# A change to a kernel

A Trainium2 kernel in raw Bass. Each change is traced through the code before it is run; then its result is given, and at the end why.

## The inputs

From the reference program:

~~~python
D_MODEL = 1024
BATCH = 1
SEQ = 512
DEPTH = 2
GRID_W = 64
CTX_LEN = 256
EPS = 1e-6
N_MOD = 6
FNET_GROUPS = 4
FNET_GROUP_DIM = 128
FNET_WIDTH = FNET_GROUPS * FNET_GROUP_DIM
SSD_HEADS = 16
SSD_HEAD_DIM = 64
SSD_INNER = SSD_HEADS * SSD_HEAD_DIM
SSD_GROUPS = 4
SSD_STATE = 128
SSD_CONV = 5
SSD_CHUNK = 128
SSD_CONV_DIM = SSD_INNER + 2 * SSD_GROUPS * SSD_STATE
EVEN_IN = FNET_WIDTH + SSD_INNER + SSD_CONV_DIM + 2 * SSD_HEADS
EVEN_OUT = FNET_WIDTH + SSD_INNER
MLA_HEADS = 16
MLA_NOPE = 64
MLA_ROPE = 32
MLA_QK = MLA_NOPE + MLA_ROPE
MLA_V = 64
MLA_Q_LORA = 384
MLA_KV_LORA = 256
ODD_IN = MLA_Q_LORA + MLA_KV_LORA + MLA_ROPE
ROPE_THETA = 10000.0
Q_BLOCK = 128
PEER_HEADS = 8
PEER_KEYS = 128
PEER_EXPERTS = PEER_KEYS * PEER_KEYS
PEER_QDIM = 256
PEER_TOPK = 16
PEER_TOKEN_BLOCK = 128
kernel_name = "hybrid_fnet_ssd_mla_peer_dit_block"
~~~

The reference program's inputs, by name, type and shape:

~~~text
x: float32 [1, 512, 1024]
c: float32 [1, 1024]
ctx: float32 [1, 256, 1024]
c_ctx: float32 [1024]
l0_w_ada: float32 [1024, 6144]
l0_b_ada: float32 [6144]
l0_norm1: float32 [1024]
l0_w_in: float32 [1024, 3616]
l0_conv_w: float32 [5, 2048]
l0_conv_b: float32 [2048]
l0_dt_bias: float32 [2, 16]
l0_a_log: float32 [2, 16]
l0_d_skip: float32 [2, 16]
l0_ssd_norm: float32 [1024]
l0_w_out: float32 [1536, 1024]
l0_norm2: float32 [1024]
l0_peer_wq: float32 [1024, 2048]
l0_peer_keys: float32 [8, 2, 128, 128]
l0_peer_u: float32 [16384, 1024]
l0_peer_v: float32 [16384, 1024]
l1_w_ada: float32 [1024, 6144]
l1_b_ada: float32 [6144]
l1_norm1: float32 [1024]
l1_w_dqkv: float32 [1024, 672]
l1_q_a_norm: float32 [384]
l1_kv_a_norm: float32 [256]
l1_w_uq: float32 [384, 1536]
l1_w_ukv: float32 [256, 2048]
l1_q_norm: float32 [96]
l1_k_norm: float32 [96]
l1_w_o: float32 [1024, 1024]
l1_norm2: float32 [1024]
l1_peer_wq: float32 [1024, 2048]
l1_peer_keys: float32 [8, 2, 128, 128]
l1_peer_u: float32 [16384, 1024]
l1_peer_v: float32 [16384, 1024]
~~~

## The kernel

This version passes the check below. Parts that the changes do not touch are left out, as marked.

~~~python
from contextlib import ExitStack
import concourse.bass as bass
from concourse import mybir
F32 = mybir.dt.float32
U32 = mybir.dt.uint32
ALU = mybir.AluOpType
ACT = mybir.ActivationFunctionType
AX_X = mybir.AxisListType.X
P = 128
D = 1024
KD = D // P
LAT, CTX = 512, 256
TL, TC = LAT // P, CTX // P
TT = TL + TC
# ... lines 15 to 20 left out
SG, SN = 4, 128
HG = HEADS // SG
# ... lines 23 to 31 left out
PH, PK, PQ, TOPK = 8, 128, 256, 16
# ... lines 33 to 41 left out
RO = XO + TT * D
# ... lines 43 to 47 left out
def up(sig, n=1):
    sig["total"] += n
    return n
def at(sig, n):
    return sig["base"] + n
def signal(core, name):
    if name not in core["signals"]:
        core["signals"][name] = {"sem": core["ctx"].enter_context(core["nc"].semaphore(name)),
                                 "base": 0, "total": 0}
    return core["signals"][name]
# ... lines 58 to 60 left out
def view(core, start, *shape):
    n = 1
    for s in shape:
        n *= s
    v = core["sb"][:, start:start + n]
    if len(shape) == 2:
        v = v.rearrange("p (a b) -> p a b", b=shape[1])
    if len(shape) == 3:
        v = v.rearrange("p (a b c) -> p a b c", b=shape[1], c=shape[2])
    return v
# ... lines 71 to 74 left out
def ring_plan(core, chunks, slots=3):
# ... lines 76 to 84 left out
def load_constants(core, d):
    nc = core["nc"]
    loaded = signal(core, "constants_loaded")
    silu_done = signal(core, "cond_silu_done")
    cond = view(core, S_COND, KD, 2)
    with nc.Block() as block:
        @block.sync
        def _(sp):
            sp.dma_start(view(core, 0, C_WORDS), d["const"]).then_inc(loaded["sem"], up(loaded, 16))
            sp.dma_start(view(core, S_COND, KD * 2), d["cond"]).then_inc(loaded["sem"], up(loaded, 16))
            sp.dma_start(view(core, S_NORM, 4 * KD), d["norms"]).then_inc(loaded["sem"], up(loaded, 16))
            sp.dma_start(view(core, XO, TL, D),
                         d["x"].rearrange("(t p) n -> p t n", p=P)).then_inc(loaded["sem"], up(loaded, 16))
            sp.dma_start(view(core, XO + TL * D, TC, D),
                         d["ctx"].rearrange("(t p) n -> p t n", p=P)).then_inc(loaded["sem"], up(loaded, 16))
            sp.wait_ge(loaded["sem"], at(loaded, 80))
        @block.scalar
        def _(act):
            act.wait_ge(loaded["sem"], at(loaded, 80))
            act.activation(cond, cond, ACT.Silu).then_inc(silu_done["sem"], up(silu_done))
    close(core)
def ada_stage(core, d, layer):
# ... lines 107 to 119 left out
    st = signal(core, "gates_stored")
    w = d[f"l{layer}_w_ada"].rearrange("(k p) n -> p k n", p=P)
    with nc.Block() as block:
        @block.sync
        def _(sp):
            sp.dma_start(bias, d[f"l{layer}_b_ada"].to_broadcast([2, 6 * D])).then_inc(b_in["sem"], up(b_in, 16))
            for c, (s, sig, _v) in enumerate(plan):
                if c >= 3:
                    sp.wait_ge(mm["sem"], at(mm, c - 2))
                sp.dma_start(view(core, RO + s * SLOT, KD, 512),
                             w[:, :, c * 512:(c + 1) * 512]).then_inc(sig["sem"], up(sig, 16))
            sp.wait_ge(add["sem"], at(add, N))
            for kind, start in ((0, 2 * D), (1, 5 * D)):
                sp.dma_start(d["gates"][layer, kind], row[:, start:start + D]).then_inc(st["sem"], up(st, 16))
            sp.wait_ge(st["sem"], at(st, 32))
        @block.tensor
        def _(pe):
            for c, (s, sig, v) in enumerate(plan):
                pe.wait_ge(sig["sem"], v)
                if c >= 4:
                    pe.wait_ge(add["sem"], at(add, c - 3))
# ... lines 141 to 144 left out
                i.then_inc(mm["sem"], up(mm))
            pe.wait_ge(add["sem"], at(add, N))
# ... lines 147 to 151 left out
            i.then_inc(tr["sem"], up(tr))
        @block.vector
        def _(dve):
            dve.wait_ge(b_in["sem"], at(b_in, 16))
            for c in range(N):
                dve.wait_ge(mm["sem"], at(mm, c + 1))
                dve.tensor_tensor(row[:, c * 512:(c + 1) * 512], core["ps"][0:2, c % 4, :],
                                  bias[:, c * 512:(c + 1) * 512], ALU.add).then_inc(add["sem"], up(add))
            dve.wait_ge(tr["sem"], at(tr, 1))
            dve.tensor_copy(cols.rearrange("p a b -> p (a b)"),
                            core["ps"][:, 4, 0:8 * KD]).then_inc(own["sem"], up(own))
            dve.wait_ge(own["sem"], own["total"])
            for n in range(2):
                c2 = cols[:, 2 * n, :].rearrange("p (k c) -> p k c", c=2)
                dve.scalar_tensor_tensor(out=c2, in0=c2, scalar=1.0, in1=bcast(norms[:, n, :], 2),
                                         op0=ALU.add, op1=ALU.mult).then_inc(own["sem"], up(own))
    close(core)
def norm_stage(core, layer, which, tiles, h2=None):
# ... lines 170 to 179 left out
    root = signal(core, "norm_root_done")
    own = signal(core, "norm_rows_ready")
    tr = signal(core, "norm_rows_turned")
    cola = signal(core, "norm_low_columns_out")
# ... lines 184 to 190 stand in the diff
                if t:
                    act.wait_ge(sq["sem"], sq["total"])
                act.activation(squares, x[:, t, :], ACT.Square,
                               accum_out=ss[:, t:t + 1]).then_inc(sq["sem"], up(sq))
            act.wait_ge(own["sem"], at(own, 1))
            act.activation(rstd[:, 0:tiles], ss[:, 0:tiles], ACT.Sqrt).then_inc(root["sem"], up(root))
            for t in range(tiles):
                c = 0 if t < TL else 1
                act.wait_ge(tr["sem"], at(tr, t + 1))
# ... lines 200 to 203 left out
                i.then_inc(cola["sem"], up(cola))
        @block.vector
        def _(dve):
            dve.wait_ge(sq["sem"], at(sq, tiles))
            dve.tensor_scalar(ss[:, 0:tiles], ss[:, 0:tiles], 1.0 / D, EPS, ALU.mult,
                              ALU.add).then_inc(own["sem"], up(own))
            dve.wait_ge(root["sem"], at(root, 1))
            dve.reciprocal(rstd[:, 0:tiles], rstd[:, 0:tiles]).then_inc(own["sem"], up(own))
            dve.wait_ge(own["sem"], own["total"])
            for t in range(tiles + 2):
                if t < tiles:
                    if t >= 2:
                        dve.wait_ge(tr["sem"], at(tr, t - 1))
                    dve.tensor_scalar(xn[:, t % 2, :], x[:, t, :], rstd[:, t:t + 1], None,
                                      ALU.mult).then_inc(own["sem"], up(own))
                if 1 <= t <= tiles:
                    u = t - 1
                    c = 0 if u < TL else 1
                    dve.wait_ge(tr["sem"], at(tr, u + 1))
# ... lines 223 to 227 left out
                    i.then_inc(colv["sem"], up(colv))
                if t >= 2 and h2 is not None:
                    u = t - 2
                    dve.wait_ge(back["sem"], at(back, u + 1))
                    dve.tensor_copy(h2[:, u, :], pair(core, 4 + 2 * (u % 2))).then_inc(out["sem"], up(out))
        @block.tensor
        def _(pe):
            for t in range(tiles + 1):
                if t < tiles:
                    pe.wait_ge(own["sem"], at(own, t + 3))
                    if t >= 2:
                        pe.wait_ge(cola["sem"], at(cola, t - 1))
                        pe.wait_ge(colv["sem"], at(colv, t - 1))
# ... lines 241 to 243 left out
                    i.then_inc(tr["sem"], up(tr))
                if t >= 1 and h2 is not None:
                    u = t - 1
                    pe.wait_ge(cola["sem"], at(cola, u + 1))
                    pe.wait_ge(colv["sem"], at(colv, u + 1))
                    if u >= 2:
                        pe.wait_ge(out["sem"], at(out, u - 1))
# ... lines 251 to 253 left out
                    i.then_inc(back["sem"], up(back))
# ... lines 255 to 264 left out
def project_stage(core, d):
# ... lines 266 to 293 left out
    with nc.Block() as block:
        @block.sync
        def _(sp):
            sp.dma_start(view(core, S_CW, 96), d["conv"]).then_inc(taps_in["sem"], up(taps_in, 16))
            for c, (s, sig, _v) in enumerate(plan):
                if c >= 2:
                    q = c - 2
                    n = 4 * (q + 1) if q < 5 else NU + 6 * (q - 4)
                    sp.wait_ge(mm["sem"], at(mm, n))
                sp.dma_start(view(core, RO + s * SLOT, KD, 512)[:, :, 0:widths[c]],
                             w[:, :, starts[c]:starts[c] + widths[c]]).then_inc(sig["sem"], up(sig, 16))
        @block.gpsimd
        def _(pool):
            for b in range(2):
                pool.memset(pad[b], 0.0).then_inc(zero["sem"], up(zero))
        @block.tensor
        def _(pe):
            def turn(u):
                v = u - NF
                pe.wait_ge(si["sem"], at(si, v + 1))
                if v >= 2:
                    pe.wait_ge(rw["sem"], at(rw, v - 1))
# ... lines 316 to 319 left out
                i.then_inc(tr["sem"], up(tr))
            for u in range(NU):
                s, sig, v = plan[u // 4]
                if u % 4 == 0:
                    pe.wait_ge(sig["sem"], v)
                if u >= 2:
                    pe.wait_ge(ev["sem"], at(ev, u - 1))
# ... lines 327 to 332 left out
                i.then_inc(mm["sem"], up(mm))
# ... lines 334 to 336 left out
            for c in range(5, 8):
                s, sig, v = plan[c]
                pe.wait_ge(sig["sem"], v)
                wt = view(core, RO + s * SLOT, KD, 512)
                for t in range(TT):
                    pe.wait_ge(ev["sem"], at(ev, NU + n - 3 if n >= 4 else NU))
# ... lines 343 to 345 left out
                    i.then_inc(mm["sem"], up(mm))
# ... lines 347 to 351 left out
                act.wait_ge(cv["sem"], at(cv, TAPS * (v + 1)))
                if v < 8:
                    if v >= 2:
                        act.wait_ge(tr["sem"], at(tr, v - 1))
# ... lines 356 to 360 left out
                               ACT.Silu).then_inc(si["sem"], up(si))
            act.wait_ge(zero["sem"], at(zero, 2))
            for u in range(NU):
                act.wait_ge(mm["sem"], at(mm, u + 1))
                o = pair(core, 2 * (u % 2))
                if u < NF:
                    act.activation(ft[:, u, :], o[:, 0:TOK], ACT.Copy).then_inc(ev["sem"], up(ev))
# ... lines 368 to 370 left out
                    act.wait_ge(cv["sem"], at(cv, TAPS * (v - 1)))
                act.activation(pad[v % 2][:, 2:2 + LAT], o[:, 0:LAT], ACT.Copy)
                act.activation(pad[v % 2][:, CO + 2:CO + 2 + CTX], o[:, LAT:TOK],
                               ACT.Copy).then_inc(ev["sem"], up(ev))
# ... lines 375 to 378 left out
                act.wait_ge(mm["sem"], at(mm, NU + n + 1))
# ... lines 380 to 383 left out
                                   ACT.Silu).then_inc(ev["sem"], up(ev))
                else:
                    act.activation(dtr[:, t, :], core["ps"][:, n % 4, 0:2 * HEADS],
                                   ACT.Copy).then_inc(ev["sem"], up(ev))
        @block.vector
        def _(dve):
            W = SEG - 4
            def rows(v):
                dve.wait_ge(tr["sem"], at(tr, v + 1))
                o = (xs[:, :, v * P:(v + 1) * P] if v < 8 else br[:, :, (v - 8) * P:(v - 7) * P])
                dve.tensor_copy(o, pair(core, 4 + 2 * (v % 2))[:, 0:TOK].rearrange(
                    "p (t n) -> p t n", n=P)).then_inc(rw["sem"], up(rw))
            dve.wait_ge(taps_in["sem"], at(taps_in, 16))
            for v in range(NU - NF):
                dve.wait_ge(ev["sem"], at(ev, NF + v + 1))
                if v >= 2:
                    dve.wait_ge(si["sem"], at(si, v - 1))
                a = acc[v % 2]
                dve.tensor_scalar(a[:, 0:W], pad[v % 2][:, 0:W], cw[:, v, 0:1], cb[:, v:v + 1],
                                  ALU.mult, ALU.add).then_inc(cv["sem"], up(cv))
                for j in range(1, TAPS):
                    dve.wait_ge(cv["sem"], cv["total"])
                    dve.scalar_tensor_tensor(out=a[:, 0:W], in0=pad[v % 2][:, j:j + W],
                                             scalar=cw[:, v, j:j + 1], in1=a[:, 0:W],
                                             op0=ALU.mult, op1=ALU.add).then_inc(cv["sem"], up(cv))
# ... lines 409 to 411 left out
def fourier_stage(core, d):
# ... lines 413 to 424 left out
    with nc.Block() as block:
        @block.sync
        def _(sp):
            sp.dma_start(cl, d["dft_lat"].rearrange("(t p) n -> p t n", p=P)).then_inc(tab["sem"], up(tab, 16))
            sp.dma_start(cc, d["dft_ctx"].rearrange("(t p) n -> p t n", p=P)).then_inc(tab["sem"], up(tab, 16))
        @block.tensor
        def _(pe):
            for n in range(N):
                if n >= 4:
                    pe.wait_ge(ev["sem"], at(ev, n - 3))
# ... lines 435 to 438 left out
                i.then_inc(mm["sem"], up(mm))
            pe.wait_ge(tab["sem"], at(tab, 32))
            pe.wait_ge(ev["sem"], at(ev, N))
            for n in range(2 * GROUPS):
                g = n // 2
                tiles, first, tb, L = ((TL, 0, cl, LAT), (TC, TL, cc, CTX))[n % 2]
                if n >= 4:
                    pe.wait_ge(po["sem"], at(po, n - 3))
# ... lines 447 to 452 left out
                i.then_inc(pm["sem"], up(pm))
        @block.vector
        def _(dve):
            for n in range(N):
                dve.wait_ge(mm["sem"], at(mm, n + 1))
                dve.tensor_copy(uv[:, n // 2, (n % 2) * 512:(n % 2 + 1) * 512],
                                core["ps"][:, n % 4, :]).then_inc(ev["sem"], up(ev))
            for n in range(2 * GROUPS):
                dve.wait_ge(pm["sem"], at(pm, n + 1))
                a, L = ((0, LAT), (LAT, CTX))[n % 2]
                dve.tensor_copy(ft[:, n // 2, a:a + L], core["ps"][:, 4 + n % 4, 0:L]).then_inc(po["sem"], up(po))
    close(core)
def ssd_stage(core, d):
# ... lines 466 to 477 left out
    rows = view(core, RO + 5376, 5, 32)
    W = TT * 2 * HEADS
    DT, DTA, ACS, EAC, NAC, TOE, CD, T0, T1 = (view(core, RO + 5536 + i * W, TT, 2 * HEADS) for i in range(9))
    flat = lambda v: v.rearrange("p a b -> p (a b)")
# ... lines 482 to 495 left out
    steps = [(r, t, g) for r in range(2) for t in order[r] for g in range(SG)]
    NS = len(steps)
    with nc.Block() as block:
        @block.sync
        def _(sp):
            sp.dma_start(flat(rows[:, 0:3, :]), d["ssd_rows"].to_broadcast([P, 96])).then_inc(ld["sem"], up(ld, 16))
        @block.scalar
        def _(act):
            act.wait_ge(ld["sem"], at(ld, 16))
            act.activation(rows[:, 3, :], rows[:, 1, :], ACT.Exp).then_inc(ex["sem"], up(ex))
            act.wait_ge(pr["sem"], at(pr, 2))
            act.activation(flat(T1), flat(T1), ACT.Exp).then_inc(ex["sem"], up(ex))
            act.wait_ge(ex["sem"], ex["total"])
            act.activation(flat(T1), flat(T1), ACT.Ln, bias=1.0).then_inc(ex["sem"], up(ex))
            act.wait_ge(pr["sem"], at(pr, 8))
            act.activation(flat(EAC), flat(ACS), ACT.Exp).then_inc(ex["sem"], up(ex))
            act.activation(flat(TOE), flat(TOE), ACT.Exp).then_inc(ex["sem"], up(ex))
            act.activation(flat(CD), flat(CD), ACT.Exp).then_inc(ex["sem"], up(ex))
            for n, (r, t, g) in enumerate(steps):
                act.wait_ge(fr["sem"], at(fr, n + 1))
                if n >= 2:
                    act.wait_ge(mo["sem"], at(mo, n - 1))
# ... lines 518 to 521 left out
                i.then_inc(eo["sem"], up(eo))
        @block.vector
        def _(dve):
            dve.wait_ge(ld["sem"], at(ld, 16))
            dve.tensor_tensor(T0, dtr, rows[:, 0:1, :].to_broadcast([P, TT, 32]),
                              ALU.add).then_inc(pr["sem"], up(pr))
            dve.wait_ge(pr["sem"], pr["total"])
            dve.scalar_tensor_tensor(out=flat(T1), in0=flat(T0), scalar=-1.0, in1=flat(T0),
                                     op0=ALU.mult, op1=ALU.min).then_inc(pr["sem"], up(pr))
            dve.wait_ge(ex["sem"], at(ex, 3))
            dve.scalar_tensor_tensor(out=flat(DT), in0=flat(T0), scalar=0.0, in1=flat(T1),
                                     op0=ALU.max, op1=ALU.add).then_inc(pr["sem"], up(pr))
            dve.wait_ge(pr["sem"], pr["total"])
            dve.scalar_tensor_tensor(out=DTA, in0=DT, scalar=-1.0,
                                     in1=rows[:, 3:4, :].to_broadcast([P, TT, 32]),
                                     op0=ALU.mult, op1=ALU.mult).then_inc(pr["sem"], up(pr))
            dve.wait_ge(sm["sem"], at(sm, 1))
# ... lines 539 to 542 left out
            i.then_inc(pr["sem"], up(pr))
            dve.tensor_copy(flat(CD), core["ps"][:, 2, 0:W]).then_inc(pr["sem"], up(pr))
            dve.wait_ge(pr["sem"], pr["total"])
            dve.tensor_tensor(flat(TOE), flat(CD), flat(ACS), ALU.subtract).then_inc(pr["sem"], up(pr))
            dve.tensor_scalar(flat(NAC), flat(ACS), -1.0, None, ALU.mult).then_inc(pr["sem"], up(pr))
            dve.tensor_tensor(rows[:, 4, 0:16], rows[:, 2, 0:16], rows[:, 2, 16:32],
                              ALU.add).then_inc(pr["sem"], up(pr))
            dve.memset(flat(HS), 0.0).then_inc(pr["sem"], up(pr))
            dve.wait_ge(pr["sem"], pr["total"])
# ... lines 552 to 556 left out
            def mask(n):
# ... lines 558 to 561 left out
                sc = core["ps"][:, 2 + n % 2, 0:P].unsqueeze(1).to_broadcast([P, HG, P])
# ... lines 563 to 589 left out
        def _(pool):
            pool.wait_ge(pr["sem"], at(pr, 3))
            pool.wait_ge(ex["sem"], at(ex, 6))
            for n, (r, t, g) in enumerate(steps):
                c = r * HEADS + g * HG
                per = lambda v: v.rearrange("p (h c) -> p h c", c=HD)
                if n >= 2:
                    pool.wait_ge(bk["sem"], at(bk, n - 1))
                pool.tensor_tensor(per(XD[:, n % 2, :]), per(xs[:, t, g * GW:(g + 1) * GW]),
                                   bcast(DT[:, t, c:c + HG], HD), ALU.mult).then_inc(xo["sem"], up(xo))
                pool.wait_ge(xo["sem"], xo["total"])
                pool.tensor_tensor(per(XE[:, n % 2, :]), per(XD[:, n % 2, :]),
                                   bcast(TOE[:, t, c:c + HG], HD), ALU.mult).then_inc(xo["sem"], up(xo))
# ... lines 603 to 662 left out
        def _(sp):
            sp.dma_start(gain, d["ssd_norm"]).then_inc(ld["sem"], up(ld, 16))
# ... lines 665 to 708 left out
        def _(pe):
            for t in range(TT):
                pe.wait_ge(gt["sem"], at(gt, TT + 3 + t))
                if t >= 2:
                    pe.wait_ge(ca["sem"], at(ca, t - 1))
                    pe.wait_ge(cv["sem"], at(cv, t - 1))
                for k in range(KD):
                    i = pe.transpose(pair(core, 2 * (t % 2))[:, k * P:(k + 1) * P],
                                     y[:, t, k * P:(k + 1) * P], ident(core))
                i.then_inc(tr["sem"], up(tr))
# ... lines 719 to 733 left out
        def _(sp):
            for c in range(2):
                sp.dma_start(wcols(c), w[:, :, c * 512:(c + 1) * 512]).then_inc(ld[c]["sem"], up(ld[c], 16))
            for n in range(2):
                sp.dma_start(gr[:, n, :], core["gates"][layer, 0, n:n + 1, :].to_broadcast([P, D])
                             ).then_inc(gl["sem"], up(gl, 16))
        @block.tensor
        def _(pe):
            n = 0
            for c in range(2):
                pe.wait_ge(ld[c]["sem"], at(ld[c], 16))
                for t in range(tiles):
                    if n >= 4:
                        pe.wait_ge(gd["sem"], at(gd, n - 3))
                    for k in range(K):
                        i = pe.matmul(core["ps"][:, n % 4, :], lhs(k, t), wcols(c)[:, k, :],
                                      start=(k == 0), stop=(k == K - 1))
                    i.then_inc(mm["sem"], up(mm))
                    n += 1
        @block.vector
        def _(dve):
            dve.wait_ge(gl["sem"], at(gl, 32))
            n = 0
            for c in range(2):
                for t in range(tiles):
                    s = slice(c * 512, (c + 1) * 512)
                    dve.wait_ge(mm["sem"], at(mm, n + 1))
                    if n >= 2:
                        dve.wait_ge(ad["sem"], at(ad, n - 1))
                    dve.tensor_tensor(prod[:, n % 2, :], core["ps"][:, n % 4, :],
                                      gr[:, 0 if t < TL else 1, s], ALU.mult).then_inc(gd["sem"], up(gd))
                    dve.wait_ge(gd["sem"], gd["total"])
                    dve.tensor_tensor(x[:, t, s], x[:, t, s], prod[:, n % 2, :],
                                      ALU.add).then_inc(ad["sem"], up(ad))
                    n += 1
# ... lines 769 to 778 left out
def mla_down_stage(core, d):
# ... lines 780 to 794 left out
    st = signal(core, "down_rows_step")
    tr = signal(core, "down_rows_turned")
    co = signal(core, "down_columns_out")
    with nc.Block() as block:
        @block.sync
        def _(sp):
            sp.dma_start(w, d["l1_w_dqkv"].rearrange("(k p) n -> p k n", p=P)).then_inc(ld["sem"], up(ld, 16))
            sp.dma_start(an, d["a_norms"]).then_inc(ld["sem"], up(ld, 16))
        @block.tensor
        def _(pe):
# ... lines 805 to 814 left out
            for t in range(TT):
                pe.wait_ge(st["sem"], at(st, 3 + 2 * t + 2))
# ... lines 817 to 825 left out
        def _(act):
            for t in range(TT):
                act.wait_ge(ev["sem"], at(ev, t + 1))
                for j, (a, b) in enumerate(((0, QL), (QL, QL + KVL))):
                    if t or j:
                        act.wait_ge(qs["sem"], qs["total"])
                    act.activation(sq[:, 0:b - a], dn[:, t, a:b], ACT.Square,
                                   accum_out=ss[:, t, j:j + 1]).then_inc(qs["sem"], up(qs))
            act.wait_ge(st["sem"], at(st, 2))
# ... lines 835 to 846 left out
        def _(dve):
# ... lines 848 to 851 left out
            dve.tensor_scalar(ss[:, :, 0:1], ss[:, :, 0:1], 1.0 / QL, EPS, ALU.mult,
                              ALU.add).then_inc(st["sem"], up(st))
            dve.tensor_scalar(ss[:, :, 1:2], ss[:, :, 1:2], 1.0 / KVL, EPS, ALU.mult,
                              ALU.add).then_inc(st["sem"], up(st))
            dve.wait_ge(qs["sem"], at(qs, 2 * TT + 1))
            dve.reciprocal(rs.rearrange("p a b -> p (a b)"),
                           rs.rearrange("p a b -> p (a b)")).then_inc(st["sem"], up(st))
            dve.wait_ge(st["sem"], st["total"])
            for t in range(TT):
                for j, (a, b) in enumerate(((0, QL), (QL, QL + KVL))):
                    dve.tensor_scalar(dn[:, t, a:b], dn[:, t, a:b], rs[:, t, j:j + 1], None,
                                      ALU.mult).then_inc(st["sem"], up(st))
            dve.wait_ge(ev["sem"], ev["total"])
            dve.tensor_copy(kpe, dn[:, :, QL + KVL:ODD_IN]).then_inc(st["sem"], up(st))
    close(core)
def mla_up_stage(core, d):
# ... lines 868 to 886 left out
    st = signal(core, "up_rows_step")
# ... lines 888 to 903 left out
    with nc.Block() as block:
        @block.sync
        def _(sp):
            sp.dma_start(wkv, d["l1_w_ukv"].rearrange("(k p) n -> p k n", p=P)).then_inc(ld["sem"], up(ld, 16))
            sp.dma_start(wq, d["l1_w_uq"].rearrange("(k p) n -> p k n", p=P)).then_inc(ld["sem"], up(ld, 16))
            sp.dma_start(view(core, S_BASE + 240, 2 * QK),
                         d["qk_norms"].to_broadcast([P, 2 * QK])).then_inc(ld["sem"], up(ld, 16))
            sp.dma_start(view(core, S_BASE + 240 + 2 * QK, 2 * TL * 16), d["rope"]).then_inc(ld["sem"], up(ld, 16))
# ... lines 912 to 937 left out
        def _(act):
# ... lines 939 to 946 left out
            for n, (q, t) in enumerate(items):
# ... lines 948 to 960 left out
                act.wait_ge(st["sem"], at(st, per_item[n][0]))
# ... lines 962 to 966 left out
        def _(dve):
            dve.wait_ge(ld["sem"], at(ld, 64))
            for n, (q, t) in enumerate(items):
# ... lines 970 to 972 left out
                if not q:
                    dve.tensor_copy(row[:, :, NOPE:], kpe[:, t:t + 1, :].to_broadcast([P, MH, ROPE])
                                    ).then_inc(st["sem"], up(st))
                    dve.wait_ge(st["sem"], st["total"])
                dve.wait_ge(ev["sem"], at(ev, 2 * n + 2))
                dve.tensor_tensor(sq, row, row, ALU.mult).then_inc(st["sem"], up(st))
                dve.wait_ge(st["sem"], st["total"])
                dve.tensor_reduce(ss, sq, AX_X, ALU.add).then_inc(st["sem"], up(st))
                dve.wait_ge(st["sem"], st["total"])
                dve.tensor_scalar(ss, ss, 1.0 / QK, EPS, ALU.mult, ALU.add).then_inc(st["sem"], up(st))
                dve.wait_ge(ro["sem"], at(ro, n + 1))
                dve.reciprocal(rs, rs).then_inc(st["sem"], up(st))
                dve.wait_ge(st["sem"], st["total"])
                dve.tensor_tensor(row, row, bcast(rs, QK), ALU.mult).then_inc(st["sem"], up(st))
                dve.wait_ge(st["sem"], st["total"])
                g = gain[:, 0 if q else 1:(0 if q else 1) + 1, :].to_broadcast([P, MH, QK])
                i = dve.tensor_tensor(row, row, g, ALU.mult).then_inc(st["sem"], up(st))
                if t < TL:
                    dve.wait_ge(st["sem"], st["total"])
# ... lines 992 to 994 left out
                    sc = sq.rearrange("p a b -> p (a b)")
                    x1s = sc[:, 0:256].rearrange("p (h c) -> p h c", c=16)
                    x2c = sc[:, 256:512].rearrange("p (h c) -> p h c", c=16)
                    dve.tensor_tensor(rot, x2, s, ALU.mult).then_inc(st["sem"], up(st))
                    dve.tensor_tensor(x1s, x1, s, ALU.mult).then_inc(st["sem"], up(st))
                    dve.tensor_tensor(x2c, x2, c, ALU.mult).then_inc(st["sem"], up(st))
                    dve.wait_ge(st["sem"], st["total"])
                    dve.tensor_tensor(x1, x1, c, ALU.mult).then_inc(st["sem"], up(st))
                    dve.tensor_tensor(x2, x1s, x2c, ALU.add).then_inc(st["sem"], up(st))
                    dve.wait_ge(st["sem"], st["total"])
                    dve.tensor_tensor(x1, x1, rot, ALU.subtract).then_inc(st["sem"], up(st))
                assert st["total"] - st["base"] == per_item[n][1]
                dve.wait_ge(st["sem"], st["total"])
                dve.tensor_copy(rot[:, 0, 0:1], row[:, 0, 0:1]).then_inc(rd["sem"], up(rd))
    close(core)
def attention_stage(core, d):
# ... lines 1011 to 1021 left out
    sc = signal(core, "scores_ready")
# ... lines 1023 to 1031 left out
    with nc.Block() as block:
        @block.tensor
        def _(pe):
            def score(n):
# ... lines 1036 to 1042 left out
                i.then_inc(sc["sem"], up(sc))
# ... lines 1044 to 1069 left out
        def _(dve):
# ... lines 1071 to 1076 left out
            def peak(n):
                b = n % 2
                dve.wait_ge(sc["sem"], at(sc, n + 1))
                if n >= 2:
                    dve.wait_ge(mx["sem"], mx["total"])
                dve.tensor_reduce(top[:, b:b + 1], pair(core, 2 * b)[:, 0:TOK], AX_X,
                                  ALU.max).then_inc(mx["sem"], up(mx))
                dve.wait_ge(mx["sem"], mx["total"])
# ... lines 1085 to 1087 left out
            for n in range(N + 3):
                if n + 1 < N:
                    peak(n + 1)
                if n < N:
# ... lines 1092 to 1094 left out
                    dve.wait_ge(mx["sem"], mx["total"])
# ... lines 1096 to 1114 left out
                    act.activation(pt[:, u % 2, :], pair(core, 4)[:, 0:TOK],
                                   ACT.Copy).then_inc(pc["sem"], up(pc))
    close(core)
H2_O = L0
# ... lines 1119 to 1135 stand in the diff
    n_tok = tiles * P
    parts = [(0, 512)] + ([(512, n_tok)] if n_tok > 512 else [])
    N = 2 * PH
    ky = signal(core, "peer_keys_loaded")
    mm = signal(core, "peer_query_done")
# ... lines 1141 to 1146 stand in the diff
            sp.dma_start(keys, d[f"keys{layer}"]).then_inc(ky["sem"], up(ky, 16))
            for c, (s, sig, _v) in enumerate(plan):
                if c >= 3:
# ... lines 1150 to 1155 stand in the diff
                pe.wait_ge(qe["sem"], at(qe, n + 1))
                if n >= 2:
                    pe.wait_ge(se["sem"], at(se, n - 1))
                for t in range(tiles):
# ... lines 1160 to 1163 left out
            for n in range(N):
                s, sig, v = plan[n // 4]
                if n % 4 == 0:
                    pe.wait_ge(sig["sem"], v)
# ... lines 1168 to 1179 left out
        def _(act):
            for n in range(N):
                act.wait_ge(mm["sem"], at(mm, n + 1))
                if n >= 2:
                    act.wait_ge(sm["sem"], at(sm, n - 1))
                act.activation(qb[:, n % 2, 0:n_tok], pair(core, 2 * (n % 2))[:, 0:n_tok],
                               ACT.Copy).then_inc(qe["sem"], up(qe))
        @block.vector
        def _(dve):
            for n in range(N):
                h, side = divmod(n, 2)
                dve.wait_ge(sm["sem"], at(sm, n + 1))
                o = sc[:, 0:tiles * PH, :].rearrange("p (t h) k -> p t h k", h=PH)
# ... lines 1193 to 1205 stand in the diff
    def take(*shape):
        n = 1
        for s in shape:
            n *= s
        v = view(core, top[0], *shape)
        top[0] += n
        return v
# ... lines 1213 to 1219 stand in the diff
    wheref = take(2, TOPK)
    cand = take(TOPK, TOPK)
    cand2 = take(TOPK, TOPK)
    score = take(TOPK)
    pick = take(TOPK).bitcast(U32)
    halves = take(2, TOPK).bitcast(U32)
    halvesf = take(2, TOPK)
    hot = take(2 * TOPK, TOPK)
    ef = take(2 * TOPK)
    shifted = take(TOPK)
    raised = take(TOPK)
    total = take(2)
    dots = take(TOPK)
    gel = take(TOPK)
    wts = take(TOPK)
    expert = take(2, TOPK).bitcast(U32)
    gate = take(2, TOPK)
    assert top[0] <= WORDS
    iota = view(core, C_IOTA, TOPK)
    flat = lambda v: v.rearrange("p a b -> p (a b)")
    sig = lambda name: signal(core, name)
    g2l = sig("peer_gates_loaded")
    rdy = sig("peer_experts_chosen")
# ... lines 1243 to 1249 stand in the diff
    dot = sig("peer_dots_ready")
    gl = sig("peer_gelu_ready")
    wt = sig("peer_weights_ready")
# ... lines 1253 to 1259 stand in the diff
        @block.sync
        def _(sp):
# ... lines 1262 to 1267 stand in the diff
                for par in range(2):
                    i = ii * 2 + par
                    pool.wait_ge(rdy["sem"], i + at(rdy, 1))
                    for k in range(TOPK):
                        pool.wait_ge(free["sem"], i * TOPK + at(free, k + 1))
                        pool.sem_inc(turn["sem"], 1)
                        pool.indirect_dma_start(slots[:, k % NSLOT, :], None, tbl,
                                                bass.IndirectOffsetOnAxis(ap=expert[:, par, k:k + 1], axis=0)
                                                ).then_inc(land[k % NSLOT]["sem"], 16)
        @block.tensor
        def _(pe):
            pe.sem_inc(free["sem"], NSLOT)
            def head(i, first, last):
                for k in range(TOPK):
                    if k % BATCH == 0:
                        pe.wait_ge(dg["sem"], i * NB + at(dg, NB + k // BATCH + 1))
                    for c in range(2):
                        mm = pe.matmul(core["ps"][:, c, :], diag[:, k % (2 * BATCH), :],
                                       slots[:, k % NSLOT, D + c * 512:D + (c + 1) * 512],
                                       start=(first and k == 0), stop=(last and k == TOPK - 1))
                    mm.then_inc(free["sem"], 1)
            with pe.Fori(0, tiles) as t:
                pe.wait_ge(rd["sem"], t + at(rd, 1))
                head(t * PH, True, False)
                with pe.Fori(1, PH - 1) as hh:
                    head(t * PH + hh, False, False)
                head(t * PH + PH - 1, False, True)
        @block.scalar
        def _(act):
            def softmax(n):
# ... lines 1298 to 1312 stand in the diff
                                             scale=wts[:, k:k + 1])
# ... lines 1314 to 1375 stand in the diff
                                         op1=ALU.add).then_inc(rdy["sem"], 1)
# ... lines 1377 to 1383 stand in the diff
            def weigh(i, par, b):
                s = slice(b * BATCH, (b + 1) * BATCH)
                dve.wait_ge(dg["sem"], i * NB + at(dg, b + 1))
# ... lines 1387 to 1406 stand in the diff
                        weigh(i, par, 2)
                        weigh(i, par, 3)
# ... lines 1409 to 1414 stand in the diff
                dve.wait_ge(xup["sem"], t + at(xup, 1))
# ... lines 1416 to 1427 stand in the diff
    up(dg, NB + steps * NB)
    up(rd, 1 + tiles)
    up(xup, tiles)
    close(core)
def store_stage(core, d):
    nc = core["nc"]
    st = signal(core, "output_stored")
    with nc.Block() as block:
        @block.sync
        def _(sp):
            sp.dma_start(d["out"].rearrange("(t p) n -> p t n", p=P),
                         view(core, XO, TL, D)).then_inc(st["sem"], up(st, 16))
            sp.wait_ge(st["sem"], at(st, 16))
    close(core)
# ... lines 1442 to 1447 stand in the diff
        load_constants(core, d)
        if "ada0" in stages:
            ada_stage(core, d, 0)
            ada_stage(core, d, 1)
# ... lines 1452 to 1463 left out
        if "peer0" in stages:
            norm_stage(core, 0, 1, TT, view(core, H2_O, TT, D))
# ... lines 1466 to 1475 left out
        if "peer1" in stages:
            norm_stage(core, 1, 1, TL, view(core, H2_O, TT, D))
# ... lines 1478 to 1481 left out
def shape_constants():
# ... lines 1483 to 1495 left out
    const[:, C_IOTA:C_IOTA + TOPK] = np.arange(TOPK)
    rows, cols = np.repeat(np.arange(LAT // 64), 64), np.arange(LAT) % 64
    inv = (np.float32(10000.0) ** (-np.arange(0, 16, 2, dtype=np.float32) / np.float32(16))).astype(np.float32)
    ang = np.concatenate([rows[:, None].astype(np.float32) * inv, cols[:, None].astype(np.float32) * inv], 1)
# ... lines 1500 to 1503 left out
def kernel(**inputs):
# ... lines 1505 to 1514 left out
    for i in range(2):
# ... lines 1516 to 1518 left out
        arrays[f"keys{i}"] = a[f"l{i}_peer_keys"].transpose(3, 0, 1, 2).reshape(P, 2 * PH * PK)
# ... lines 1520 to 1528 left out
    arrays["qk_norms"] = np.concatenate([a["l1_q_norm"], a["l1_k_norm"]]).reshape(1, 2 * QK)
    for n in ("l1_w_dqkv", "l1_w_uq", "l1_w_ukv", "l1_w_o"):
        arrays[n] = a[n]
    arrays = {k: np.ascontiguousarray(v) for k, v in arrays.items()}
# ... lines 1533 to 1538 stand in the diff
    return r.results[0]["out"].reshape(1, LAT, D)
~~~

## The check

Each version is built for the chip and then run in the instruction-level simulator with its race detector on. The run must end, and the outputs must be finite and agree with the reference within bounds. A version can fail by a data race, a semaphore race, a deadlock, NaN or inf, wrong values, a read of memory that it has not written, or a refusal by the build. The simulator fills memory that was never written with NaN and refuses most reads of bytes that still belong to an earlier tile.

## Change 1, to the kernel above

~~~diff
--- before.py
+++ after.py
@@ -184,7 +184,16 @@
     colv = signal(core, "norm_high_columns_out")
     back = signal(core, "norm_columns_turned_back")
     out = signal(core, "norm_h2_out")
+    st = signal(core, "norm_h2_stored")
     with nc.Block() as block:
+        @block.sync
+        def _(sp):
+            if h2 is None:
+                return
+            for t in range(tiles):
+                sp.wait_ge(out["sem"], at(out, t + 1))
+                sp.dma_start(core["h2_rows"][t], h2[:, t, :]).then_inc(st["sem"], up(st, 16))
+            sp.wait_ge(st["sem"], st["total"])
         @block.scalar
         def _(act):
             for t in range(tiles):
@@ -1119,17 +1128,17 @@
 SC_O = H2_O + TT * D
 KY_O = SC_O + (TT * PH + 1) * 2 * PK
 Q_O = KY_O + 2 * PH * PK
-NSLOT = 8
+NSLOT = TOPK
 ROWS = 2 * D
 G2_O = RO + NSLOT * ROWS
-W_O = KY_O
+W_O = G2_O + 2 * D
 BATCH = 4
 def peer_score_stage(core, d, layer, tiles):
     nc = core["nc"]
     ht = view(core, HO, KD, TOK)
     keys = view(core, KY_O, 2 * PH, PK)
     qb = view(core, Q_O, 2, TOK)
-    sc = view(core, SC_O, TT * PH + 1, 2 * PK)
+    sc = view(core, SC_O, TT * PH, 2 * PK)
     w = d[f"l{layer}_peer_wq"].rearrange("(k p) n -> p k n", p=P)
     C = PH * PQ // 512
     plan = ring_plan(core, C)
@@ -1141,6 +1150,7 @@
     qe = signal(core, "peer_query_out")
     sm = signal(core, "peer_scores_done")
     se = signal(core, "peer_scores_out")
+    st = signal(core, "peer_scores_stored")
     with nc.Block() as block:
         @block.sync
         def _(sp):
@@ -1150,6 +1160,15 @@
                     sp.wait_ge(mm["sem"], at(mm, 4 * (c - 2)))
                 sp.dma_start(view(core, RO + s * SLOT, KD, 512),
                              w[:, :, c * 512:(c + 1) * 512]).then_inc(sig["sem"], up(sig, 16))
+            rows = core["score_rows"]
+            dst = rows[0:tiles * PH].rearrange("(t h) p k -> p t h k", h=PH)
+            src = sc[:, 0:tiles * PH, :].rearrange("p (t h) k -> p t h k", h=PH)
+            for h in range(PH):
+                sp.wait_ge(se["sem"], at(se, 2 * h + 2))
+                sp.dma_start(dst[:, :, h, :], src[:, :, h, :]).then_inc(st["sem"], up(st, 16))
+            sp.dma_start(rows[tiles * PH:tiles * PH + 2].rearrange("n p k -> p n k"),
+                         sc[:, 0:2, :]).then_inc(st["sem"], up(st, 16))
+            sp.wait_ge(st["sem"], st["total"])
         @block.tensor
         def _(pe):
             def score(n):
@@ -1193,13 +1212,11 @@
                 dve.tensor_copy(o[:, :, h, side * PK:(side + 1) * PK],
                                 pair(core, 4 + 2 * (n % 2))[:, 0:n_tok].rearrange("p (t k) -> p t k", k=PK)
                                 ).then_inc(se["sem"], up(se))
-            dve.memset(sc[:, tiles * PH, :], 0.0).then_inc(se["sem"], up(se))
     close(core)
 def peer_gather_stage(core, d, layer, tiles):
     nc = core["nc"]
     steps = tiles * PH
     x = view(core, XO, TT * D)
-    sc = view(core, SC_O, (TT * PH + 1) * 2 * PK)
     slots = view(core, RO, NSLOT, ROWS)
     g2 = view(core, G2_O, 2 * D)
     top = [W_O]
@@ -1213,7 +1230,7 @@
     h = take(D)
     diag = take(BATCH * 2, P)
     gated = take(D)
-    cur = take(2, PK)
+    ahead = take(4, PK)
     cur2 = take(2, PK)
     best = take(2, TOPK)
     where = take(2, TOPK).bitcast(U32)
@@ -1243,7 +1260,8 @@
     cho = sig("peer_choice_step")
     ctn = sig("peer_choice_turn")
     exd = sig("peer_softmax_raised")
-    hst = sig("peer_row_staged")
+    hst = sig("peer_row_loaded")
+    scl = [sig(f"peer_scores{n}_loaded") for n in range(2)]
     turn = sig("peer_gather_turn")
     free = sig("peer_slot_used")
     land = [sig(f"peer_slot{s}_landed") for s in range(NSLOT)]
@@ -1253,7 +1271,8 @@
     dg = sig("peer_diagonals_ready")
     rd = sig("peer_tile_read")
     xup = sig("peer_tile_added")
-    CH = 27
+    hfree = sig("peer_row_used")
+    CH = 26
     NB = TOPK // BATCH
     tbl = d[f"experts{layer}"]
     with nc.Block() as block:
@@ -1262,6 +1281,22 @@
             for n in range(2):
                 sp.dma_start(g2[:, n * D:(n + 1) * D],
                              core["gates"][layer, 1, n:n + 1, :].to_broadcast([P, D])).then_inc(g2l["sem"], up(g2l, 16))
+            rows = core["score_rows"].rearrange("n p k -> p n k")
+            h2 = core["h2_rows"].rearrange("t p n -> p t n")
+            for n in range(2):
+                sp.dma_start(flat(ahead[:, 2 * n:2 * n + 2, :]), rows[:, n, :]).then_inc(scl[n]["sem"], 16)
+            with sp.Fori(0, tiles) as t:
+                sp.wait_ge(hfree["sem"], t + at(hfree, 1))
+                sp.dma_start(h, h2[:, bass.ds(t, 1), :].rearrange("p a n -> p (a n)")).then_inc(hst["sem"], 16)
+                with sp.Fori(0, PH // 2) as hh:
+                    for n in range(2):
+                        i = t * PH + hh * 2 + n
+                        sp.wait_ge(cho["sem"], i * CH + at(cho, CH))
+                        sp.dma_start(flat(ahead[:, 2 * n:2 * n + 2, :]),
+                                     rows[:, bass.ds(i + 2, 1), :].rearrange("p a k -> p (a k)")
+                                     ).then_inc(scl[n]["sem"], 16)
+            for n in range(2):
+                sp.wait_ge(scl[n]["sem"], at(scl[n], 16 * (steps // 2 + 1)))
         @block.gpsimd
         def _(pool):
             with pool.Fori(0, steps // 2) as ii:
@@ -1298,15 +1333,15 @@
                 act.wait_ge(cho["sem"], n)
                 act.activation(raised, shifted, ACT.Exp, accum_out=total[:, 0:1]).then_inc(exd["sem"], 1)
             act.sem_inc(dg["sem"], NB)
-            softmax(at(cho, 19))
+            softmax(at(cho, 18))
             with act.Fori(0, steps) as i:
                 for b in range(NB):
                     s = slice(b * BATCH, (b + 1) * BATCH)
                     act.wait_ge(dot["sem"], i * TOPK + at(dot, (b + 1) * BATCH))
                     act.activation(gel[:, s], dots[:, s], ACT.Gelu).then_inc(gl["sem"], 1)
                     if b == 1:
-                        softmax(i * CH + at(cho, CH + 19))
-                    act.wait_ge(free["sem"], i * TOPK + at(free, b * BATCH + 4))
+                        softmax(i * CH + at(cho, CH + 18))
+                    act.wait_ge(free["sem"], i * TOPK + at(free, NSLOT - BATCH + b * BATCH))
                     act.wait_ge(wt["sem"], i * NB + at(wt, b + 1))
                     for k in range(b * BATCH, (b + 1) * BATCH):
                         ins = act.activation(diag[:, k % (2 * BATCH), :], ident(core), ACT.Copy,
@@ -1314,62 +1349,61 @@
                     ins.then_inc(dg["sem"], 1)
         @block.vector
         def _(dve):
-            def choose(i, par, first):
-                dve.tensor_scalar(flat(cur), sc[:, bass.ds(i * 2 * PK, 2 * PK)], 1.0, None,
-                                  ALU.mult).then_inc(cho["sem"], 1)
-                dve.wait_ge(cho["sem"], first + 1)
+            def choose(i, par, first, loaded):
+                cur = ahead[:, 2 * par:2 * par + 2, :]
+                dve.wait_ge(scl[par]["sem"], loaded)
                 dve.sem_inc(ctn["sem"], 1)
                 for s in range(2):
                     dve.max(best[:, s, 0:8], cur[:, s, :]).then_inc(cho["sem"], 1)
-                dve.wait_ge(cho["sem"], first + 3)
+                dve.wait_ge(cho["sem"], first + 2)
                 dve.sem_inc(ctn["sem"], 1)
                 for s in range(2):
                     dve.max_index(where[:, s, 0:8], best[:, s, 0:8], cur[:, s, :]).then_inc(cho["sem"], 1)
                     dve.match_replace(cur2[:, s, :], best[:, s, 0:8], cur[:, s, :],
                                       LOWEST).then_inc(cho["sem"], 1)
-                dve.wait_ge(cho["sem"], first + 7)
+                dve.wait_ge(cho["sem"], first + 6)
                 dve.sem_inc(ctn["sem"], 1)
                 for s in range(2):
                     dve.max(best[:, s, 8:16], cur2[:, s, :]).then_inc(cho["sem"], 1)
-                dve.wait_ge(cho["sem"], first + 9)
+                dve.wait_ge(cho["sem"], first + 8)
                 dve.sem_inc(ctn["sem"], 1)
                 for s in range(2):
                     dve.max_index(where[:, s, 8:16], best[:, s, 8:16], cur2[:, s, :]).then_inc(cho["sem"], 1)
                 dve.tensor_tensor(cand, bcast(best[:, 0, :], TOPK),
                                   best[:, 1:2, :].to_broadcast([P, TOPK, TOPK]), ALU.add).then_inc(cho["sem"], 1)
-                dve.wait_ge(cho["sem"], first + 12)
+                dve.wait_ge(cho["sem"], first + 11)
                 dve.sem_inc(ctn["sem"], 1)
                 dve.max(score[:, 0:8], flat(cand)).then_inc(cho["sem"], 1)
                 dve.tensor_copy(flat(wheref), flat(where)).then_inc(cho["sem"], 1)
-                dve.wait_ge(cho["sem"], first + 14)
+                dve.wait_ge(cho["sem"], first + 13)
                 dve.sem_inc(ctn["sem"], 1)
                 dve.max_index(pick[:, 0:8], score[:, 0:8], flat(cand)).then_inc(cho["sem"], 1)
                 dve.match_replace(flat(cand2), score[:, 0:8], flat(cand), LOWEST).then_inc(cho["sem"], 1)
-                dve.wait_ge(cho["sem"], first + 16)
+                dve.wait_ge(cho["sem"], first + 15)
                 dve.sem_inc(ctn["sem"], 1)
                 dve.max(score[:, 8:16], flat(cand2)).then_inc(cho["sem"], 1)
-                dve.wait_ge(cho["sem"], first + 17)
+                dve.wait_ge(cho["sem"], first + 16)
                 dve.sem_inc(ctn["sem"], 1)
                 dve.max_index(pick[:, 8:16], score[:, 8:16], flat(cand2)).then_inc(cho["sem"], 1)
                 dve.tensor_scalar(shifted, score, score[:, 0:1], None, ALU.subtract).then_inc(cho["sem"], 1)
-                dve.wait_ge(cho["sem"], first + 19)
+                dve.wait_ge(cho["sem"], first + 18)
                 dve.tensor_scalar(halves[:, 0, :], pick, 4, None, ALU.logical_shift_right).then_inc(cho["sem"], 1)
                 dve.tensor_scalar(halves[:, 1, :], pick, 15, None, ALU.bitwise_and).then_inc(cho["sem"], 1)
+                dve.wait_ge(cho["sem"], first + 20)
+                dve.tensor_copy(flat(halvesf), flat(halves)).then_inc(cho["sem"], 1)
                 dve.wait_ge(cho["sem"], first + 21)
-                dve.tensor_copy(flat(halvesf), flat(halves)).then_inc(cho["sem"], 1)
-                dve.wait_ge(cho["sem"], first + 22)
                 dve.tensor_tensor(hot, bcast(flat(halvesf), TOPK),
                                   iota.unsqueeze(1).to_broadcast([P, 2 * TOPK, TOPK]),
                                   ALU.is_equal).then_inc(cho["sem"], 1)
-                dve.wait_ge(cho["sem"], first + 23)
+                dve.wait_ge(cho["sem"], first + 22)
                 hot4 = hot.rearrange("p (s k) j -> p s k j", s=2)
                 dve.tensor_tensor(hot4, hot4, wheref.unsqueeze(2).to_broadcast([P, 2, TOPK, TOPK]),
                                   ALU.mult).then_inc(cho["sem"], 1)
-                dve.wait_ge(cho["sem"], first + 24)
+                dve.wait_ge(cho["sem"], first + 23)
                 dve.tensor_reduce(ef, hot, AX_X, ALU.add).then_inc(cho["sem"], 1)
                 dve.wait_ge(exd["sem"], i + at(exd, 1))
                 dve.reciprocal(total[:, 1:2], total[:, 0:1]).then_inc(cho["sem"], 1)
-                dve.wait_ge(cho["sem"], first + 26)
+                dve.wait_ge(cho["sem"], first + 25)
                 dve.tensor_scalar(gate[:, par, :], raised, total[:, 1:2], None, ALU.mult).then_inc(cho["sem"], 1)
                 dve.scalar_tensor_tensor(out=expert[:, par, :], in0=ef[:, 0:TOPK], scalar=float(PK),
                                          in1=ef[:, TOPK:2 * TOPK], op0=ALU.mult,
@@ -1377,7 +1411,7 @@
             def dot_batch(i, b):
                 for k in range(b * BATCH, (b + 1) * BATCH):
                     s = k % NSLOT
-                    dve.wait_ge(land[s]["sem"], i * 32 + at(land[s], 16 * (k // NSLOT + 1)))
+                    dve.wait_ge(land[s]["sem"], i * 16 + at(land[s], 16))
                     u = slots[:, s, 0:D]
                     dve.tensor_tensor_reduce(u, u, h, 1.0, 0.0, ALU.mult, ALU.add,
                                              dots[:, k:k + 1]).then_inc(dot["sem"], 1)
@@ -1387,20 +1421,20 @@
                 dve.wait_ge(gl["sem"], i * NB + at(gl, b + 1))
                 dve.tensor_tensor(wts[:, s], gel[:, s], gate[:, par, s], ALU.mult).then_inc(wt["sem"], 1)
             dve.sem_inc(rd["sem"], 1)
+            dve.sem_inc(hfree["sem"], 1)
             dve.wait_ge(g2l["sem"], at(g2l, 32))
-            choose(0, 0, at(cho, 0))
+            choose(0, 0, at(cho, 0), at(scl[0], 16))
             with dve.Fori(0, tiles) as t:
-                dve.tensor_scalar(h, view(core, H2_O, TT * D)[:, bass.ds(t * D, D)], 1.0, None,
-                                  ALU.mult).then_inc(hst["sem"], 1)
                 with dve.Fori(0, PH // 2) as hh:
                     for par in range(2):
                         i = t * PH + hh * 2 + par
-                        dve.wait_ge(hst["sem"], t + at(hst, 1))
+                        dve.wait_ge(hst["sem"], t * 16 + at(hst, 16))
                         dot_batch(i, 0)
                         dot_batch(i, 1)
                         dve.wait_ge(cho["sem"], i * CH + at(cho, CH))
                         weigh(i, par, 0)
-                        choose(i + 1, 1 - par, i * CH + at(cho, CH))
+                        choose(i + 1, 1 - par, i * CH + at(cho, CH),
+                               (t * (PH // 2) + hh) * 16 + at(scl[1 - par], 16 + 16 * par))
                         weigh(i, par, 1)
                         dot_batch(i, 2)
                         dot_batch(i, 3)
@@ -1409,6 +1443,7 @@
                 dve.wait_ge(free["sem"], t * PH * TOPK + at(free, NSLOT + PH * TOPK))
                 dve.tensor_tensor(gated, pair(core, 0), g2[:, bass.ds((t // TL) * D, D)],
                                   ALU.mult).then_inc(rd["sem"], 1)
+                dve.sem_inc(hfree["sem"], 1)
                 dve.wait_ge(rd["sem"], t + at(rd, 2))
                 xt = x[:, bass.ds(t * D, D)]
                 dve.tensor_tensor(xt, xt, gated, ALU.add).then_inc(xup["sem"], 1)
@@ -1416,12 +1451,15 @@
     up(rdy, steps + 1)
     up(cho, (steps + 1) * CH)
     up(exd, steps + 1)
-    up(hst, tiles)
+    up(hst, 16 * tiles)
+    up(hfree, tiles + 1)
+    for s in scl:
+        up(s, 16 * (steps // 2 + 1))
     up(turn, steps * TOPK)
     up(ctn, 8 * (steps + 1))
     up(free, NSLOT + steps * TOPK)
     for s in land:
-        up(s, 32 * steps)
+        up(s, 16 * steps)
     up(dot, steps * TOPK)
     up(gl, steps * NB)
     up(wt, steps * NB)
@@ -1442,6 +1480,7 @@
 def program(nc, d, stages):
     with ExitStack() as ctx:
         core = {"nc": nc, "ctx": ctx, "signals": {}, "gates": d["gates"],
+                "h2_rows": d["h2_rows"], "score_rows": d["score_rows"],
                 "sb": ctx.enter_context(nc.sbuf_tensor("arena", [P, WORDS], F32)),
                 "ps": ctx.enter_context(nc.psum_tensor("banks", [P, 8, 512], F32))}
         core["ring"] = [signal(core, f"ring_slot{s}_loaded") for s in range(3)]
@@ -1533,6 +1572,8 @@
     nc = bacc.Bacc("TRN2", target_bir_lowering=False, num_devices=1)
     d = {k: nc.dram_tensor(k, v.shape, F32, kind="ExternalInput").ap() for k, v in arrays.items()}
     d["gates"] = nc.dram_tensor("gates", (2, 2, 2, D), F32, kind="Internal").ap()
+    d["h2_rows"] = nc.dram_tensor("h2_rows", (TT, P, D), F32, kind="Internal").ap()
+    d["score_rows"] = nc.dram_tensor("score_rows", (TT * PH + 2, P, 2 * PK), F32, kind="Internal").ap()
     d["out"] = nc.dram_tensor("out", (LAT, D), F32, kind="ExternalOutput").ap()
     program(nc, d, ALL)
     r = run_bass_kernel_spmd(nc, [arrays], core_ids=[0])
~~~

### Trace

1. Hunks in order.
 - `norm_stage`: a sync program stores `h2[:, t, :]` to DRAM `h2_rows[t]`; new semaphore `norm_h2_stored`.
 - Constants: `NSLOT` 8 to 16, `W_O` moved to `G2_O + 2 * D`; the `sc` view loses its last row.
 - `peer_score_stage`: SP stores scores to `score_rows`; the padding memset goes; new semaphore `peer_scores_stored`.
 - `peer_gather_stage`: `cur` becomes `ahead` (4, PK), with semaphores `scl[0..1]`, `hfree` and a DMA-driven `hst`; `CH` 27 to 26. SP loops load `h` and `ahead`. ACT waits, all `choose` offsets, the `land` wait and the end totals are renumbered.
 - `program`/`kernel`: two Internal DRAM tensors.

2. h2 store. DVE writes by `dve.tensor_copy(h2[:, u, :], ...).then_inc(out["sem"], ...)`, u = 0 to tiles-1. SP waits `at(out, t + 1)`: t=0 needs 1, t=5 needs 6, and `out` reaches exactly `tiles`. A completion increment of an in-order engine covers row t. All stores share `st`, but the only wait is for the whole total, 96 or 64, which the Trainium skill's DMA page accepts as everything landed. With `h2 is None` SP issues nothing. Shapes: `core["h2_rows"][t]` is [128, 1024], as is the source.

3. Score store. DVE does 16 copies, n = 2h+side, each incrementing `se`. SP waits `2 * h + 2`: h=0 at 2, h=7 at 16, so both halves of head h are written for every tile. The slice `dst[:, :, h, :]` is p, t, k, matching `src`, with the partition as dim 0. The last DMA copies rows 0 and 1 (t=0, heads 0 and 1), complete at `se` = 4. It fills `score_rows` rows 48, 49 (or 32, 33). The tensor has 50 rows.
 Does the removed memset strand a wait? Its increment was the 17th; the printed PE wait uses `n - 1`, at most 14. Nothing needs 17.

4. Space. slots: 16 × 2048 = 32768 words from RO, g2 2048 more, so `W_O` = RO + 34816. The takes: h 1024, diag 1024, gated 1024, ahead 512, cur2 256, best and where 64, wheref 32, cand and cand2 512, score and pick 32, halves and halvesf 64, hot 512, ef 32, shifted and raised 32, total 2, dots/gel/wts 48, expert and gate 64: 5234 words. The end is RO + 40050.
 The old end was KY_O + 4978, with KY_O = L0 + 6144 + 12544 = L0 + 18688. The old slots and g2 ended at RO + 18432, and h2 at L0 was live beside them. If L0 follows them, the old end was at least RO + 42098, above the new one. L0 and WORDS are on left-out lines; on that ordering the assert holds.

5. Do slots now land on live data? Slots cover the old h2, score and key areas. Gather's printed code now reads those only from DRAM: `h` through `core["h2_rows"]`, scores through `core["score_rows"]`. The stores out of them end with `sp.wait_ge(st["sem"], st["total"])` inside their own Blocks, before the gather Block. x lies below RO. No overlap with anything still read.

6. `choose` counts. Completions: max 2, index/replace 6, max 8, index and cand 11, max and copy 13, index/replace 15, max 16, index and shifted 18, halves 20, halvesf 21, hot 22, product 23, ef 24, reciprocal 25, gate 26. Each wait matches: cand2 is read after 15, `score[:, 8:16]` after 16, pick after 18, halves after 20, hot after 22, reciprocal's result after 25. `CH` = 26 is right. Softmax waits for first+18, when `shifted` is done; in the loop `CH + 18` belongs to choose(i+1). The `ctn` increments number eight, as its total says.
 Did the removed `first + 1` wait protect something? The next `choose` now starts by overwriting `best`; its readers finished before the previous `first + 11` wait passed. `wait_ge(cho, i * CH + CH)` before `weigh` also covers the previous choice through `gate`.

7. `ahead` loads. Slot 0 gets rows 0, 2, ..., steps; slot 1 gets 1, 3, ..., steps+1. Initial loads bring each `scl` to 16. At i = 2m, par 0, choose(2m+1) needs slot 1 with m+1 loads: `m * 16 + 16`. At i = 2m+1, choose(2m+2) needs slot 0 with m+2 loads: `m * 16 + 32`. First: i=0 waits 16 on scl[1]; i=1 waits 32 on scl[0]. Middle: i=23, m=11, waits 208, the 13th load, row 24. Last: i=47, m=23, waits 400 = 16 × 25, row 48.
 Overwriting: SP waits `(i + 1) * 26` on `cho`, choose(i) through `gate` and so all its reads of `ahead`, before replacing slot i%2. choose(i) itself waited for the previous load of that slot, so no two loads share one semaphore in flight. Row i+2 tops out at 49, in bounds.

8. `h`. DVE's first `sem_inc(hfree)` lets tile 0 load; DVE waits `t * 16 + 16` on `hst`. The next `hfree` is a bare `sem_inc`, which does not mark engine completion, and it follows `gated`, still in flight. Could a dot still be reading `h`? DVE waited `free` ≥ 16 + 128(t+1); those matmuls follow `dg`, set by ACT after `dot` reached its full count. Every read of `h` is therefore complete. `gated` does not touch `h`. Total `hfree` is tiles+1, as declared.

9. Can SP and DVE block each other? SP in tile t waits for choose(8t) to choose(8t+7). choose(8t+7) runs in step 8t+6 and needs a row loaded after choose(8t+5). The last choice in tile t, choose(8t+8), needs the row SP loads after choose(8t+6), all inside tile t's SP loop. SP then waits `hfree` = t+2, released at the tile's end, while DVE needs row 8t+9 only in the next tile, and that was loaded after choose(8t+7). No cycle.

10. Sixteen slots. PE starts `free` at 16. Pool's gather k of step i waits `16i + k + 1`: step 0 runs freely; step 1, k=0 needs 17, that is matmul 0 of step 0. That matmul follows the in-place dot of the slot through `gl`, `wt`, `dg`. `land[s]` gets 16 per step and DVE waits `16i + 16`; the next gather into s cannot start before that wait passed. Total 16 × steps fits.
 Diagonals: batch b reuses batch b-2, needing `free` = 16 + 16i + 4b - 4 = 16i + 12 + 4b, which is `NSLOT - BATCH + b * BATCH`. Step 0, b=2 waits 20: four matmuls done. Correct.
 `expert[:, par]` is rewritten by choose(i+2) in step i+1, after DVE saw all 16 landings of step i.

11. Legality and layer 1. The new DMAs are plain fp32 on SP, DRAM to or from SBUF, with partitions outermost. `"p a n -> p (a n)"` merges a size-1 dim after `bass.ds`, so no stride conflict is inherent; the builder's handling of it is not printed. Layer 1 rewrites the DRAM tensors: `hst` was waited for by DVE, and SP waits both `scl` totals before the Block ends. New semaphores total about 13 against the Trainium skill's 256; the full count cannot be formed.

12. Weighing. Nothing fails in the printed lines. The riskiest access is the DMA into `h` released by a bare `sem_inc`; it closes by `dve.wait_ge(free["sem"], t * PH * TOPK + at(free, NSLOT + PH * TOPK))`. The remaining doubt is the unseen layout constants and the dynamic DRAM slice. The forecast is a pass.

Verdict before the run: it passes the check (chance of passing: 85 in 100).

### Result

The version passed the check.

## Why change 1 passed

A near version failed with a data race:

~~~text
RaceCondition: Single-core race (core 0)
WRITE(arena) without proper synchronization with prior op READ(arena) which is PE instruction #2277, but this WRITE is only synchronized with PE instructions through #2275.
Prior Instruction I-5536 :  PE Matmult out=[dt.float32@banks_set+512:[[4096, 128], [1, 512]]] in=[dt.float32@arena_set+9728:[[53208, 128], [1, 512]], dt.float32@arena_set+44032:[[53208, 128], [1, 128]]] start_tensor_calc=True stop_tensor_calc=False tile_size=(128, 128) tile_position=(0, 0)  update:S[peer_slot_used]++1
[cut]
~~~

From that version to this one:

~~~diff
--- before.py
+++ after.py
@@ -1342,5 +1342,5 @@
                     if b == 1:
                         softmax(i * CH + at(cho, CH + 18))
-                    act.wait_ge(free["sem"], i * TOPK + at(free, b * BATCH + 4))
+                    act.wait_ge(free["sem"], i * TOPK + at(free, NSLOT - BATCH + b * BATCH))
                     act.wait_ge(wt["sem"], i * NB + at(wt, b + 1))
                     for k in range(b * BATCH, (b + 1) * BATCH):
~~~

The riskiest spot is the reuse of `diag`, eight blocks deep: batch b overwrites the blocks of batch b-2, so ACT must know that those matmuls have read them. `free` starts at `NSLOT`, now 16, and each k adds one, so batch b-2 of step i is finished at 16 + 16i + 4(b-1) = 16i + 12 + 4b. That is what `at(free, NSLOT - BATCH + b * BATCH)` asks for.

The near version kept `b * BATCH + 4`, right only while `NSLOT` was 8 (8 - 4 + 4b). With 16 it is 8 short: in step 0, batch 2 waits for 12, which PE's opening `pe.sem_inc(free["sem"], NSLOT)` already meets.

The message names a PE matmul that reads the arena at 9728 and, 128 wide, at 44032, with `start_tensor_calc=True` and an update of `peer_slot_used`. That fits k = 0, c = 1 of a tile's first head, reading slot 0 and `diag[:, 0, :]`. The message does not name the writer; it is likely ACT's Copy at k = 8, which lands on the same block.

The deciding rule comes from the code: a wait that asks for finished matmuls, on a count that starts at `NSLOT`, must move with `NSLOT`. Pool's wait `at(free, k + 1)` spends the opening credit instead and rightly stays as it was. The message fits the rule: it reports a write that is not ordered behind a matmul's read of `diag`.

On a chip. No chip run of this version is shown, and a pass in the simulator leaves that open.

The trace in hindsight. The forecast was right. Step 10 decided it: "16i + 12 + 4b" recounts correctly, and its first case, 20 in step 0 for b = 2, is exactly the order the near version lacks. No step that the verdict rests on is proved false. Step 5 is wrong in one harmless detail: the slots end at RO + 32768, while on step 4's ordering the old keys start at KY_O, at least RO + 37120, so the slots do not reach the key area.

Step 4 left the layout open, resting on a guess about `L0` and `WORDS`. The near message bears on it: operands at 9728 and 44032 put RO at 8192 and `W_O` at 43008, so the takes end at 48242, below the printed row step of 53208. Step 11's doubt about the `bass.ds` slice of DRAM is settled for the build and the simulator by the pass. Step 12 ranked `h` as the riskiest access; the near version shows that `diag` was the one that broke.

To carry over. When a slot count also primes a free-slot semaphore, recompute every wait on that semaphore from the new initial value, including waits that guard a different buffer, such as the diagonals here.
